# A change to a kernel

A Trainium2 kernel in Tile. Each change is traced through the code before it is run; then its result is given, and at the end why.

## The inputs

From the reference program:

~~~python
D_MODEL = 1024
BATCH = 1
SEQ = 512
DEPTH = 1
CHUNK = 64
MEM_LEN = 256
CONV_DIM = D_MODEL
CONV_WIDTH = 3
SB_HEADS = 16
SB_HEAD_DIM = 64
SB_DIM = SB_HEADS * SB_HEAD_DIM
SB_BLOCK = 128
X_HEADS = 4
X_HEAD_DIM = 256
X_DIM = X_HEADS * X_HEAD_DIM
N_BRANCH = 3
D_FF = 4 * D_MODEL
EPS = 1e-6
IN_SPLITS = [CONV_DIM, CONV_DIM, CONV_DIM, SB_DIM, SB_DIM, SB_DIM, X_DIM, N_BRANCH * D_MODEL]
IN_COLS = int(sum(IN_SPLITS))
DEPTH_2 = 2
HEAD_DIM = 64
H_A = D_MODEL // (2 * HEAD_DIM)
A_PREV_CHUNKS = 8
MAX_REL_DIST = 256
H_B = D_MODEL // (2 * HEAD_DIM)
H_B_KV = H_B // 4
B_WINDOW = 128
B_PREV_CHUNKS = B_WINDOW // CHUNK
ATTN_PROJ = 3 * H_A * HEAD_DIM + H_B * HEAD_DIM + 2 * H_B_KV * HEAD_DIM
D_INNER = 2 * D_MODEL
SSM_HEAD_DIM = 64
SSM_HEADS = D_INNER // SSM_HEAD_DIM
SSM_GROUPS = 4
SSM_STATE = 128
SSM_CONV = 4
SSD_CHUNK = 64
SSM_CONV_CH = D_INNER + 2 * SSM_GROUPS * SSM_STATE
SSM_PROJ = D_INNER + SSM_CONV_CH + SSM_HEADS
FFN_CONV = 3
def setup_inputs(seed=0):
    out = dict(first_inputs(seed))
    for name, value in second_inputs(seed + 1).items():
        if name != "x":
            out[name + "_2"] = value
    return out
def setup_inputs(seed=0):
    import zlib
    import numpy as np
    out = dict(_drawn_inputs(seed))
    spreads = {}
    factors = {'g_mem': 8.0,
     'q_norm_g': 8.0,
     'k_norm_g': 8.0,
     'g_mlp': 2.67,
     'relpos_table_2': 114.864,
     'q_norm_a_2': 26.733,
     'k_norm_a_2': 25.725,
     'q_norm_b_2': 25.92,
     'k_norm_b_2': 27.817,
     'sinks_2': 7.637,
     'ssm_conv_b_2': 20.656,
     'ffn_conv_b_2': 32.77,
     'norm_ffn_2': 8.0,
     'ssm_a_log_2': 25.368,
     'ssm_d_2': 26.99,
     'ssm_norm_2': 43.091,
     'ssm_dt_bias_2': 6.883}
    for name, (base, spread) in spreads.items():
        noise = np.random.default_rng([zlib.crc32(name.encode()), seed]).standard_normal(out[name].shape)
        drawn = base * np.exp(spread * noise) if base else spread * noise
        out[name] = __import__('jax').numpy.asarray(drawn.astype(out[name].dtype))
    for name, factor in factors.items():
        out[name] = (out[name] * factor).astype(out[name].dtype)
    return out
~~~

## The kernel

This version passes the check below. Parts that the changes do not touch are left out, as marked.

~~~python
import heapq
from contextlib import ExitStack
import concourse.bass as bass
import concourse.tile as tile
from concourse import mybir
from concourse._compat import with_exitstack
from concourse.masks import make_identity
F32 = mybir.dt.float32
F32R = mybir.dt.float32r
AF = mybir.ActivationFunctionType
ALU = mybir.AluOpType
AX = mybir.AxisListType
# ... lines 13 to 16 left out
NT = 4
D = 1024
KD = 8
# ... lines 20 to 33 left out
TABLES = {AF.Exp: "exp", AF.Ln: "exp", AF.Silu: "silu", AF.Sigmoid: "sigmoid"}
COLS = {}
_n = 0
for _name, _w in (
    ("gmem", 8), ("gmix", 8), ("gmlp", 8), ("gm0", 8), ("gm1", 8), ("gf0", 8), ("gf1", 8),
    ("conv", 24), ("fcw0", 66), ("fcw1", 66), ("fcb0", 22), ("fcb1", 22), ("scw", 96), ("scb", 24),
    ("xqg", 2), ("xkg", 2), ("qag", 1), ("kag", 1), ("qbg", 1), ("kbg", 1), ("sink", 8),
# ... lines 41 to 45 left out
class Job:
    def __init__(self, pieces, nk, nc, run, pre=None):
# ... lines 48 to 51 left out
        self.pre = pre
        self.speed = 0.6
        self.source = None
        self.after = None
# ... lines 56 to 58 left out
def kernel_body(ctx: ExitStack, tc: tile.TileContext, ins: dict, out: bass.AP, parts=(1, 2, 3, 4, 5)):
# ... lines 60 to 65 left out
    class pe:
        @staticmethod
        def matmul(o, lhsT, rhs, **kw):
            n = rhs.free_size()
            now[0] += max(n / 2400.0 + 0.003, 0.108) if rhs.dtype == F32R else max(n / 600.0, 0.2)
            nc.tensor.matmul(o, lhsT=lhsT, rhs=rhs, **kw)
# ... lines 72 to 75 left out
    class Engine:
        def __init__(self, real, fixed, rate, chained=False):
            self.real = real
            self.fixed = fixed
            self.rate = rate
            self.chained = chained
            self.free = 0.0
            self.table = None
        def __getattr__(self, name):
            fn = getattr(self.real, name)
            if name in ("dma_start", "preload_act_table_set"):
                return fn
            def call(*args, **kw):
                o = kw["out"] if "out" in kw else args[0]
                t = max(self.free, now[0], done[0] if self.chained else 0.0)
                table = TABLES.get(kw.get("func"))
                if table and table != self.table:
# ... lines 93 to 99 stand in the diff
    act = Engine(nc.scalar, 0.16, 1400.0)
    dve = Engine(nc.vector, 0.13, 960.0)
    pool = Engine(nc.gpsimd, 0.25, 500.0, True)
    def lighter(a, b, more):
        return b if max(b.free, now[0]) + more < a.free else a
    def spawn(gen, delay=0.0):
        count[0] += 1
        heapq.heappush(tasks, (now[0] + delay, count[0], gen))
    def step():
        ready, n, gen = heapq.heappop(tasks)
# ... lines 110 to 119 left out
    cp = ctx.enter_context(tc.tile_pool(name="const", bufs=1))
    wp = ctx.enter_context(tc.tile_pool(name="w", bufs=1))
    up = ctx.enter_context(tc.tile_pool(name="u8", bufs=14))
# ... lines 123 to 138 left out
    def bank(tag, nm="p"):
        while not room(tag):
# ... lines 141 to 148 left out
        freed[tag].append(max(done[0], now[0]))
    def hand_over():
        live["g"] -= 1
        live["t"] += 1
    def u8(nm, dt=F32):
        return up.tile([128, 2048], dt, tag="u8", name=nm)
    def t2(nm, dt=F32, n=512):
        return tp.tile([128, n], dt, tag="t2", name=nm)
    def small(nm, n=8):
        return sm.tile([128, n], F32, tag=f"s{n}", name=nm)
    def r3(ap, a):
# ... lines 160 to 167 stand in the diff
    ident = cp.tile([128, 128], F32, tag="ident", name="ident")
    cmask = cp.tile([128, 128], F32, tag="cmask", name="cmask")
    smask = cp.tile([128, 128], F32, tag="smask", name="smask")
    mhalf = cp.tile([128, 8], F32, tag="mhalf", name="mhalf")
    onesf = cp.tile([128, 128], F32, tag="onesf", name="onesf")
    one = cp.tile([128, 1], F32, tag="one", name="one")
    halves = cp.tile([128, 2], F32, tag="halves", name="halves")
    cols = cp.tile([128, NCOLS], F32, tag="cols", name="cols")
    def col(name, i=0, n=1):
        return cols[:, COLS[name] + i:COLS[name] + i + n]
    def setup_consts():
# ... lines 179 to 181 left out
        for i in range(2):
            dve.memset(halves[64 * i:64 * i + 64, i:i + 1], 1.0)
            dve.memset(halves[64 - 64 * i:128 - 64 * i, i:i + 1], 0.0)
# ... lines 185 to 191 left out
    def pump():
        while tasks and tasks[0][0] <= now[0]:
            step()
    def drain():
        while tasks:
            step()
    def until(ready):
        limit = now[0] + 500.0
        while not ready():
# ... lines 201 to 205 left out
    def vacant():
        while not room("t"):
            yield 0.3
    class Flow:
# ... lines 210 to 215 left out
        def stages(self, n, fns):
            for k, (fn, g) in enumerate(zip(fns, self.gaps)):
                when = getattr(fn, "when", None)
                while self.at[k] < n or not room(*getattr(fn, "need", ("t", 0))) or (when and not when()):
# ... lines 220 to 223 left out
        def run(self, units):
            while units:
                while self.count - self.at[-1] >= self.cap:
                    yield 0.3
                spawn(self.stages(self.count, units.pop(0)))
# ... lines 229 to 234 left out
    def load(i):
        if i >= len(jobs) or i in raws or jobs[i].pieces is None:
# ... lines 237 to 239 left out
        for lo, hi, ap in j.pieces:
            sp.dma_start(out=r[:, :, lo:hi], in_=ap.rearrange("(k p) c -> p k c", p=128))
        raws[i] = r
    late = []
    def split_hi(i, c):
        j = jobs[i]
        if c == 0:
            for n in (i, i + 1):
                if n < len(jobs) and jobs[n].ahead is not None:
                    jobs[n].ahead()
                    jobs[n].ahead = None
            if j.prefetch is not None:
                j.prefetch(i)
            load(i)
            load(next((n for n in range(i + 1, len(jobs)) if jobs[n].pieces is not None), i))
# ... lines 255 to 260 left out
        if j.after is not None:
# ... lines 262 to 265 left out
    def split_lo():
        while late:
            late.pop(0)()
    class W:
        def __init__(self, i):
            self.i = i
        def get(self, k, c0, c1):
            j = jobs[self.i]
            kq = max(1, 512 // j.nc)
            h, l = split[self.i][k // kq]
            o = (k % kq) * j.nc
            return h[:, o + c0:o + c1], l[:, o + c0:o + c1]
# ... lines 278 to 280 left out
    def run_jobs():
        chunks = [(i, c) for i, j in enumerate(jobs) for c in range(max(1, j.nk * j.nc // 512))]
        st = {"n": 0, "used": 0}
        def more(limit, upto=None):
            while limit > 0 and st["n"] < len(chunks):
                i, c = chunks[st["n"]]
                if upto is not None and i > upto:
                    return
                if upto is None and st["used"] - freed_chunks[0] >= WB:
# ... lines 290 to 295 left out
        for i, j in enumerate(jobs):
            if j.pre is not None:
                j.pre()
# ... lines 299 to 312 left out
    def mm3(ps, sh, sl, mh, ml, first, last):
        pe.matmul(ps, lhsT=sh, rhs=mh, start=first, stop=False)
        pe.matmul(ps, lhsT=sh, rhs=ml, start=False, stop=False)
        pe.matmul(ps, lhsT=sl, rhs=mh, start=False, stop=last)
    class Feat:
# ... lines 318 to 324 left out
        def part(self, i):
            if i not in self.parts:
                self.parts[i] = (u8(f"{self.nm}h{i}", F32R), u8(f"{self.nm}l{i}", F32R))
            return self.parts[i]
        def at(self, k, a=0, b=None):
            b = self.n if b is None else b
# ... lines 331 to 333 left out
        def mark(self, k, a=0, b=None):
            for t in range(a, self.n if b is None else b, 128):
                self.got.add((k, t))
        def ready(self, k, a, b):
            return all((k, t) in self.got for t in range(a, b, 128))
        def rd(self, k, a=0, b=None):
            b = self.n if b is None else b
# ... lines 341 to 344 left out
        def put(self, k, src, a=0, b=None, tag=None):
            if len(src.shape) == 3:
# ... lines 347 to 350 left out
                if self.gain:
                    y = r3(t2("xg"), 4)
                    dve.tensor_tensor(out=y, in0=src, in1=col(self.gain, k, 4).rearrange("p (q o) -> p q o", o=1)
# ... lines 354 to 369 left out
    def jobA(wap, c0, X, evac, width=256, pieces=None, pre=None, between=None):
        nf = (width + 127) // 128
        def run(w):
            quota[0] = 2
            x = X()
            ps = {}
            def part(ft, ks):
# ... lines 377 to 379 left out
                for k in ks:
                    wh, wl = w.get(k, ft * 128, ft * 128 + m)
                    xh, xl = x.rd(k)
                    mm3(ps[ft][0:m], wh, wl, xh, xl, k == 0, k == KD - 1)
            lo, hi = range(0, 4), range(4, KD)
            if between is None:
                for ft in range(nf):
                    for k in range(0, KD, 2):
                        part(ft, range(k, k + 2))
                        if k + 2 == KD:
# ... lines 390 to 392 left out
            else:
                part(0, lo)
                yield
                part(1, lo)
                yield
                yield
                part(0, hi)
# ... lines 400 to 403 left out
                part(1, hi)
# ... lines 405 to 408 left out
        if pieces is None:
            pieces = [(0, width, wap[:, c0:c0 + width])]
        jobs.append(Job(pieces, KD, width, run, pre))
    def jobB(wap, r0, nk, c0, X, k0, state, first, last, evac, ntt=NT, width=512, pre=None):
        def run(w):
            x = X()
            quota[0] = ntt if first and not last else 2
            for tt in range(ntt):
                if first:
                    state[tt] = bank("g", "gb")
                ps = state[tt][:, 0:width]
                for k in range(nk):
                    wh, wl = w.get(k, 0, width)
                    xh, xl = x.rd(k0 + k, tt * 128, tt * 128 + 128)
                    mm3(ps, xh, xl, wh, wl, first and k == 0, last and k == nk - 1)
# ... lines 424 to 430 left out
        jobs.append(Job([(0, width, wap[r0:r0 + nk * 128, c0:c0 + width])], nk, width, run, pre))
        if ntt < NT:
            jobs[-1].speed = 1
    def projB(wap, r0, nk, c0, X, evac, ntt=NT, pre=None, k0=0, cut=None, mid=None):
        state = {}
        n = 0
        for m in cut or [4] * (nk // 4):
            jobB(wap, r0 + n * 128, m, c0, X, k0 + n, state, n == 0, n + m == nk, evac, ntt, 512,
                 pre if n == 0 else mid)
            n += m
# ... lines 441 to 450 left out
    def scaled_add(ps, scale, tt, half):
        xa = x_half(tt, half)
        dve.scalar_tensor_tensor(out=xa, in0=ps, scalar=scale[:, tt:tt + 1], in1=xa, op0=ALU.mult, op1=ALU.add)
# ... lines 454 to 517 left out
    def seven(wap, r0, nk, H, scale):
# ... lines 519 to 524 left out
        def get(nm, i, j):
            if nm not in R:
                R[nm] = u8("b" + nm)
            sp.dma_start(out=r3(R[nm][:, 0:w], hk), in_=dram(i, j))
        def add(nm, i, j):
# ... lines 530 to 564 left out
        after = (add("0", 1, 2), None, add("0", 2, 2), add("1", 1, 2), add("0", 2, 1), None, None)
# ... lines 566 to 615 left out
    def normer(holder, gain, row):
# ... lines 617 to 629 left out
        def scale(tt):
# ... lines 631 to 667 left out
        if tt not in holder["got"]:
# ... lines 669 to 680 left out
    def first_block():
# ... lines 682 to 743 left out
        def head_norm_T(ps, tt, half, dst, gname, rs=None):
# ... lines 745 to 749 left out
            for i in range(2):
                j = t2("hj")
                act.activation(out=j[:, 0:256], in_=ps[:, i * 256:(i + 1) * 256], func=AF.Square, scale=sc,
                               accum_out=ms[:, i:i + 1])
# ... lines 754 to 787 left out
        def v_evac(half):
            def evac(tt, ps):
                if 0 not in vM:
                    vM[0] = u8("vM")
                act.activation(out=vM[0][:, tt * 1024 + half * 512:tt * 1024 + half * 512 + 512], in_=ps,
                               func=AF.Copy, scale=mrs(tt))
            return evac
        def q_evac(half):
            def evac(tt, ps):
                if half not in qT:
                    qT[half] = u8("qT")
                spawn(head_norm_T(ps, tt, half, qT[half], "xqg"))
# ... lines 800 to 802 left out
        for half in range(2):
            projB(ins["w_mem_kv"], 0, KD, half * 512, lambda: M["m"], k_evac(half), ntt=2)
        for half in range(2):
            projB(ins["w_mem_kv"], 0, KD, D + half * 512, lambda: M["m"], v_evac(half), ntt=2)
        jobs[0].pre = start
        for half in range(2):
            projB(w_in, 0, KD, 6 * D + half * 512, lambda: H["h"], q_evac(half), pre=drain if half == 0 else None)
        def cross_units():
            st["ox"] = Feat("ox", KD)
            units = []
            for h in range(4):
                pT = {}
                for tt in range(4):
                    c = {}
                    def s0(h=h, tt=tt, c=c):
# ... lines 818 to 824 left out
                        dve.tensor_reduce(out=m, in_=S, axis=AX.X, op=ALU.max, negate=True)
                        c["s"] = (S, m)
                    def s0b(c=c):
                        S, m = c["s"]
                        e = t2("xe")
                        den = small("xd", 1)
                        act.activation(out=e[:, 0:256], in_=S, func=AF.Exp, bias=m, accum_out=den)
                        rel("t")
                        c["e"], c["d"] = e, den
                    def s0c(c=c):
                        e, den = c["e"], c["d"]
                        dve.reciprocal(out=den, in_=den)
                        dve.tensor_scalar(out=e[:, 0:256], in0=e[:, 0:256], scalar1=den, scalar2=None, op0=ALU.mult)
# ... lines 838 to 846 left out
                    def s2(h=h, tt=tt, c=c, pT=pT):
                        if tt != 3:
                            return
                        for d in range(2):
# ... lines 851 to 854 left out
                            spawn(st["ox"].put(2 * h + d, ps, tag="t"))
# ... lines 856 to 860 left out
        def sv_evac(half):
            def evac(tt, ps):
                if half not in v:
                    v[half] = u8(f"v{half}")
                act.copy(v[half][:, tt * 512:(tt + 1) * 512], ps)
            return evac
        def start_cross():
            drain()
            act.preload_act_table_set("natural_log_exp_and_others")
            spawn(cross_units())
        for half in range(2):
            projB(w_in, 0, KD, 5 * D + half * 512, lambda: H["h"], sv_evac(half),
                  pre=start_cross if half == 0 else None)
        qk = {}
        def qk_evac(which, p0):
            def evac(ft, ps):
                p = p0 + ft
                if which == 0:
                    if ft == 0:
                        qk[p0] = u8("qk")
                    qk[p] = qk[p0]
                dst = qk[p][:, (which * 2 + ft) * 512:(which * 2 + ft + 1) * 512]
                if which == 0:
                    act.activation(out=dst, in_=ps, func=AF.Copy, scale=0.125)
                else:
                    act.copy(dst, ps)
                    if ft == 1:
                        spawn(sb.run(sb_units(p0)), 1.5)
            return evac
        def sb_units(p0):
            units = []
            for p in (p0, p0 + 1):
                for tt in range(4):
                    c = {}
                    n = (tt + 1) * 128
                    for g in range(2):
# ... lines 897 to 900 left out
                        def sz(p=p, tt=tt, g=g, c=c):
                            if g == 0:
                                i = p % 2
                                c["q"] = by_head(qk[p][:, i * 512 + tt * 128:i * 512 + tt * 128 + 128])
# ... lines 905 to 912 left out
                        def s1(g=g, c=c):
                            z, e = c[g]
                            act.activation(out=e, in_=e, func=AF.Exp)
                            act.activation(out=e, in_=e, func=AF.Ln, bias=one)
# ... lines 917 to 926 left out
                        def s2b(g=g, c=c, hide=hide):
                            act.activation(out=c[g], in_=c[g], func=AF.Exp)
# ... lines 929 to 937 left out
                        def s4(p=p, tt=tt, g=g, c=c):
# ... lines 939 to 948 left out
                            if "osb" not in st:
                                st["osb"] = Feat("osb", KD)
                            spawn(st["osb"].put(p, ps[:, 0:128], tt * 128, tt * 128 + 128, "t"))
# ... lines 952 to 971 left out
        def conv_evac(which, k0):
            def evac(ft, ps):
# ... lines 974 to 978 left out
                elif which == 1:
# ... lines 980 to 982 left out
                    w = [col("conv", 3 * k + i) for i in range(3)]
                    dve.tensor_scalar(out=y, in0=u, scalar1=w[2], scalar2=None, op0=ALU.mult)
                    dve.scalar_tensor_tensor(out=y[:, 1:], in0=u[:, 0:511], scalar=w[1], in1=y[:, 1:],
                                             op0=ALU.mult, op1=ALU.add)
                    dve.scalar_tensor_tensor(out=y[:, 2:], in0=u[:, 0:510], scalar=w[0], in1=y[:, 2:],
                                             op0=ALU.mult, op1=ALU.add)
                    cv["y", k] = y
                else:
                    if k == 0:
                        st["cv"] = Feat("cv", KD)
                    y = cv.pop(("y", k))
                    dve.tensor_mul(y, ps, y)
                    spawn(st["cv"].put(k, y), 0.8)
# ... lines 996 to 1000 left out
        def gate_evac(k0, br):
            def evac(ft, ps):
                k = k0 + ft
                if br == 2:
                    if k % 4 == 0:
                        mg[k // 4] = u8("mg")
# ... lines 1007 to 1015 left out
        def out_evac(k0, br):
            def evac(ft, ps):
# ... lines 1018 to 1021 left out
                pool.tensor_tensor(out=m, in0=m, in1=g, op=ALU.add)
                if br == 0:
                    if k == 0:
                        st["mh"] = Feat("mh", KD)
                    spawn(st["mh"].put(k, m), 2.0)
            return evac
        for i in range(4):
            jobA(w_in, 9 * D + i * 256, lambda: H["h"], gate_evac(2 * i, 2), pre=drain if i == 0 else None)
# ... lines 1030 to 1038 left out
        G = {}
        for half in range(2):
            projB(ins["w_out"], 0, KD, half * 512, lambda: st["mh"], residual(half), pre=load_x if half == 0 else None)
        F = {}
        def up_evac(g, k0):
            def evac(ft, ps):
                if k0 + ft == 0:
                    F[g] = Hidden("ff", KD) if g < 3 else Feat("ff", KD)
# ... lines 1047 to 1050 left out
                def rest():
# ... lines 1052 to 1056 left out
                    F[g].got.add(("r", k0 + ft))
                    yield
                spawn(rest(), 0.8)
            return evac
        def up(g, i, pre=None):
            jobA(ins["w_up"], g * 1024 + i * 256, lambda: G["h"], up_evac(g, 2 * i),
                 between=(lambda: None) if g == 0 and i == 0 else None, pre=pre)
        def down(g):
            return seven(ins["w_down"], g * 1024, KD, lambda: F[g], lambda sign: G["by token"](sign, 2))
# ... lines 1066 to 1068 left out
            p = down(g)
            jobs.append(p[0])
            for i, ps in enumerate((p[1:3], p[3:5], p[5:7], ())):
                up(g + 1, i, (lambda g=g: F[g + 1].work()) if i == 3 and g < 2 else None)
                jobs.extend(ps)
        for half in range(2):
            projB(ins["w_down"], 3 * 1024, KD, half * 512, lambda: F[3],
                  residual(half, True, lambda: G["by token"](1, 2)),
                  pre=(lambda: hooks.update(x=hooks["next1"])) if half == 0 else None)
    def attn(G):
        w = ins["attn_w_in_2"]
# ... lines 1080 to 1087 stand in the diff
            rs = rs_of(G, tt)
            sc = small("asc", 1)
            dve.tensor_scalar(out=sc, in0=rs, scalar1=0.125, scalar2=None, op0=ALU.mult)
            act.activation(out=sq[:, 0:n], in_=src, func=AF.Square, scale=sc)
            yield HN[0]
            ms = small("am", 8)
            dve.tensor_reduce(out=ms[:, 0:nh], in_=r3(sq[:, 0:n], nh), axis=AX.X, op=ALU.add)
            r = rstd_of(ms[:, 0:nh], nh, "ar")
            yield HN[1]
            dve.tensor_scalar(out=r, in0=r, scalar1=rs, scalar2=None, op0=ALU.mult)
            y = t2("ay")
# ... lines 1099 to 1113 left out
            act.activation(out=r3(dst[:, 0:np_ * 512], np_)[:, :, tt * 128:tt * 128 + 128],
                           in_=r3(ps[:, 0:np_ * 128], np_), func=AF.Copy, scale=col(gname))
            rel("t")
            S[key, tt] = True
        def ev_norm(key, gname):
            def evac(tt, ps):
                if key not in S:
                    S[key] = u8(key)
                spawn(head_norm(ps, 8, S[key], tt, gname, False, key))
# ... lines 1123 to 1125 left out
        def ev_va(tt, ps):
            if "va" not in S:
                S["va"] = u8("va")
            act.activation(out=S["va"][:, tt * 512:(tt + 1) * 512], in_=ps, func=AF.Copy, scale=rs_of(G, tt))
            S["va", tt] = True
        def ev_kvb(tt, ps):
            if "kb" not in S:
                S["kb"] = u8("kbT")
                S["vb"] = t2("vb")
            act.activation(out=S["vb"][:, tt * 128:(tt + 1) * 128], in_=ps[:, 128:256], func=AF.Copy,
                           scale=rs_of(G, tt))
            S["vb", tt] = True
            spawn(head_norm(ps[:, 0:128], 2, S["kb"], tt, "kbg", True, "kb"))
            pump()
            return True
        def units_of(kind):
            units = []
            for tt in range(NT):
                for pr in range(4):
                    c = {}
                    n = (tt + 1) * 128 if kind == "a" else min(256, (tt + 1) * 128)
                    nb = n // 128
                    t0 = tt + 1 - nb
# ... lines 1149 to 1155 stand in the diff
                            S_ = bank("t", "as")[:, 0:n]
                            e = t2("ae")[:, 0:n]
                            m = small("sm", 1)
                            if kind == "a":
                                if tt == 1 and h == 0:
                                    load_bias(0)
                                k = S["ka"][:, pr * 512:pr * 512 + n]
                                pe.matmul(S_, lhsT=q, rhs=k, start=True, stop=True)
                                far = max(0, n - 256)
# ... lines 1165 to 1187 stand in the diff
                                act.activation(out=se, in_=col("sink", 2 * pr + g), func=AF.Exp, bias=m)
                            c[g] = (e, den, se)
                        def s2(c=c, g=g):
                            e, den, se = c[g]
# ... lines 1192 to 1198 stand in the diff
                            for j in range(nb):
                                pe.transpose(ps[:, j * 128:(j + 1) * 128], c[g][:, j * 128:(j + 1) * 128], ident)
                            p = t2("apT")
                            act.copy(p[:, 0:n], ps[:, 0:n])
                            rel("t")
                            c["p", g] = p
                        def s4(pr=pr, tt=tt, c=c, g=g, nb=nb, t0=t0):
                            if g == 0:
                                return
                            assert ("v" + kind, tt) in S
                            ps = bank("t", "ao")
                            for j in range(nb):
                                for i in range(2):
                                    h = 2 * pr + i
                                    o = (t0 + j) * 512 + h * 64 if kind == "a" else (t0 + j) * 128 + (pr // 2) * 64
                                    vv = S["va" if kind == "a" else "vb"][:, o:o + 64]
# ... lines 1215 to 1217 left out
                            if "o" not in oT:
                                oT["o"] = Feat("oT", KD)
                            spawn(oT["o"].put(pr + (4 if kind == "b" else 0), ps[:, 0:128], tt * 128, tt * 128 + 128, "t"))
                        s0.need, s3.need, s4.need = ("t", 1), ("t", 1), ("t", g)
                        sz.when = lambda tt=tt: ("q" + kind, tt) in S and ("k" + kind, tt) in S
                        if kind == "a":
                            sz.when = lambda tt=tt: ("qa", tt) in S and ("bias", 1) in S
                            s4.when = lambda: "va end" in S
                        units.append((sz, s0, s1, s2, s3, s4))
            return units
        X = lambda: G["h"]
# ... lines 1229 to 1234 stand in the diff
            spawn(Flow(LA[0:5] + (0,), LA[5], LA[6]).run(units_of("b") + units_of("a")), 5.0)
        jobB(w, 0, KD, 2048, X, 0, {}, True, True, ev_kvb, width=256, pre=load_rel)
# ... lines 1237 to 1243 stand in the diff
            jobB(wo, 512, 4, half * 512, O, 4, {}, True, True, residual(half, False), pre=va_end)
        for half in range(2):
            jobB(wo, 0, 4, half * 512, O, 0, {}, True, True, residual(half),
                 pre=(lambda: hooks.update(x=hooks["next2"])) if half == 0 else None)
    def conv_silu(ps, R, taps, bias, dst, done):
        g = t2("fg")
        dve.tensor_mul(g, ps, R)
        y = t2("fy") if dst is None else dst
        dve.tensor_scalar(out=y, in0=g, scalar1=taps[-1], scalar2=None, op0=ALU.mult)
        for s in range(1, len(taps)):
            dve.scalar_tensor_tensor(out=y[:, s:], in0=g[:, 0:512 - s], scalar=taps[-1 - s], in1=y[:, s:],
                                     op0=ALU.mult, op1=ALU.add)
        yield CS[0]
        act.activation(out=y, in_=y, func=AF.Silu, bias=bias)
        yield CS[1]
        done(y)
    def conv_ffn(layer, G, nxt):
        w = ins["ffn_w_in_2"][layer]
        wo = ins["ffn_w_out_2"][layer]
        F = {}
        gt = {}
        def gate_evac(k0):
            def evac(ft, ps):
# ... lines 1267 to 1269 left out
                spawn(conv_silu(ps, G["R"], [col(f"fcw{layer}", 3 * k + i) for i in range(3)],
                                col(f"fcb{layer}", k), None, done))
                pump()
            return evac
        def up_evac(k0, g, base):
            def evac(ft, ps):
# ... lines 1276 to 1280 left out
                if g == 2:
                    dve.tensor_mul(y, ps, y)
                    spawn(F[g].put(k - base, y), 0.9)
                    return
                dve.tensor_mul(F[g].slot(k - base), ps, y)
                F[g].got.add(("r", k - base))
            return evac
        groups = ((0, 8), (8, 8), (16, 6))
        X = lambda: G["h"]
        p = []
        for g, (base, n) in enumerate(groups):
            if p:
                jobs.append(p.pop(0))
            for i in range(n // 2):
                k0 = base + 2 * i
                jobA(w, k0 * 128, X, gate_evac(k0), between=between(G) if k0 == 0 else None)
                jobs.extend(p[0:1])
                jobA(w, FF2 + k0 * 128, X, up_evac(k0, g, base),
                     pre=(lambda g=g: F[g].work()) if i == n // 2 - 1 and g < 2 else None)
# ... lines 1300 to 1305 left out
        for half in range(2):
            projB(wo, 16 * 128, 6, half * 512, lambda: F[2], residual(half, True, lambda: G["by token"](1, 1)),
                  cut=[2, 4], pre=(lambda: hooks.update(x=hooks[nxt])) if half == 0 else None)
    def ssm(G):
        w = ins["ssm_w_in_2"]
        wo = ins["ssm_w_out_2"]
        X = lambda: G["h"]
        S = {}
        acs_dram = dp.tile([32, 512], F32, tag="acs", name="acs_dram")
        tot_dram = dp.tile([128], F32, tag="tot", name="tot_dram")
        tok = cp.tile([128, 4, 4, 32], F32, tag="tok", name="tok")
        DT, AC, WJ, EL = 0, 1, 2, 3
        def dt_evac(ft, ps):
            spawn(dt_task(ps))
            pump()
        def dt_task(ps):
# ... lines 1322 to 1336 left out
            dve.tensor_tensor(out=tt4(x), in0=tt4(x),
                              in1=col("dtb", 0, 32).rearrange("p (o h) -> p o h", o=1).to_broadcast([128, 4, 32]),
                              op=ALU.add)
            dve.scalar_tensor_tensor(out=e, in0=x, scalar=-1.0, in1=x, op0=ALU.mult, op1=ALU.max)
            yield 1.5
            act.activation(out=e, in_=e, func=AF.Exp, scale=-1.0)
            a = small("acol", 32)
            act.activation(out=a, in_=col("alog", 0, 32), func=AF.Exp)
            yield 1.2
            dve.tensor_scalar(out=r, in0=e, scalar1=2.0, scalar2=None, op0=ALU.add)
# ... lines 1347 to 1352 left out
            for c in reversed(cs[:-1]):
                dve.scalar_tensor_tensor(out=p, in0=p, scalar=c, in1=r, op0=ALU.add, op1=ALU.mult)
            dve.scalar_tensor_tensor(out=p, in0=p, scalar=1.0, in1=e, op0=ALU.add, op1=ALU.mult)
            yield 2.0
            dve.tensor_scalar(out=x, in0=x, scalar1=0.0, scalar2=None, op0=ALU.max)
            dve.scalar_tensor_tensor(out=tok[:, DT].rearrange("p j h -> p (j h)"), in0=p, scalar=2.0, in1=x,
                                     op0=ALU.mult, op1=ALU.add)
# ... lines 1360 to 1368 left out
            for j in range(4):
                s = slice(j * 128, (j + 1) * 128)
                dve.tensor_tensor_scan(out=acs[q, s], data0=one[q].to_broadcast([32, 128]), data1=p3[q, s],
                                       initial=0.0, op0=ALU.mult, op1=ALU.add)
# ... lines 1373 to 1389 left out
            S["et"] = cp.tile([128, 4, 32], F32, tag="et", name="et")
            for dst, src in ((tok[:, WJ], d), (tok[:, EL], tok[:, AC].rearrange("p j h -> p (j h)")), (S["et"], tb)):
                act.activation(out=dst.rearrange("p j h -> p (j h)"), in_=src, func=AF.Exp)
            yield
        def x_evac(g, f0):
            def evac(ft, ps):
                k = f0 + ft
                ch = g * 4 + k
                if k == 0:
                    S["x", g] = u8("sx")
                def done(y):
                    spawn(rest(y), 0.8)
# ... lines 1402 to 1410 left out
                spawn(conv_silu(ps, G["R"], [col("scw", 4 * ch + i) for i in range(4)], col("scb", ch), None, done))
                pump()
                if k == 3:
                    spawn(ssd_units(g), SD_START[g])
            return evac
        def bc_evac(g):
            def evac(ft, ps):
                ch = 16 + 4 * ft + g
                if ft == 0:
                    S["bc", g] = u8("bc")
                bcT = S["bc", g]
                def done(y):
                    if ft == 1:
                        spawn(rest(), 0.8)
# ... lines 1425 to 1443 left out
                spawn(conv_silu(ps, G["R"], [col("scw", 4 * ch + i) for i in range(4)], col("scb", ch),
# ... lines 1445 to 1447 left out
        def z_evac(g):
            def evac(tt, ps):
                if tt == 0:
                    S["z", g] = u8("sz")
                act.activation(out=S["z", g][:, tt * 512:(tt + 1) * 512], in_=ps, func=AF.Silu,
                               scale=rs_of(G, tt))
# ... lines 1454 to 1457 left out
        def ssd_units(g):
# ... lines 1459 to 1461 left out
            for tt in range(4):
# ... lines 1463 to 1472 left out
                def prep(tt=tt, c=c):
# ... lines 1474 to 1477 left out
                    for i in range(2):
                        for h in range(4):
                            m = c["m", i][:, h * 128:(h + 1) * 128]
                            k = 8 * g + 4 * i + h
                            act.activation(out=m, in_=m, func=AF.Relu, scale=-1.0, bias=tok[:, AC, tt, k:k + 1])
                def decay(tt=tt, c=c):
                    for i in range(2):
                        act.activation(out=c["m", i], in_=c["m", i], func=AF.Exp, scale=-1.0)
                def mask(tt=tt, c=c):
                    x = S["x", g][:, tt * 512:(tt + 1) * 512]
                    y = t2("y")
                    pool.tensor_tensor(out=r3(y, 8), in0=r3(x, 8), in1=bc8(col("dskip", 8 * g, 8)), op=ALU.mult)
# ... lines 1490 to 1547 left out
                def scale(tt=tt, c=c):
# ... lines 1549 to 1574 left out
        def outp(g, last):
            def pre():
# ... lines 1577 to 1579 left out
            for half in range(2):
                projB(wo, g * 512, 4, half * 512, lambda: S["yT", g], residual(half, last),
                      pre=pre if half == 0 else None)
# ... lines 1583 to 1654 left out
    ], axis=1))
# ... lines 1656 to 1680 left out
~~~

## The check

Each version is built for the chip and then run in the instruction-level simulator with its race detector on. The run must end, and the outputs must be finite and agree with the reference within bounds. A version can fail by a data race, a semaphore race, a deadlock, NaN or inf, wrong values, a read of memory that it has not written, or a refusal by the build. The simulator fills memory that was never written with NaN and refuses most reads of bytes that still belong to an earlier tile. Tile gives a tile its slot at its first write; tiles of one tag take their slots in the order in which the code first writes them, while other ready work may be reordered; a deadlock over slots is found when the kernel is built.

## Change 1, to the kernel above

~~~diff
--- before.py
+++ after.py
@@ -93,7 +93,7 @@
                     self.table = table
                     t += 1.3
                 n = o.free_size() / (2 if name == "tensor_scalar" else 1)
-                self.free = t + self.fixed + n / self.rate
+                self.free = t + self.fixed + n / self.rate + (1.4 if kw.get("op") == ALU.pow and n == 8 else 0.0)
                 done[0] = max(done[0], self.free)
                 return fn(*args, **kw)
             return call
@@ -160,8 +160,16 @@
         return ap.rearrange("p (a b) -> p a b", a=a)
     def f(ap):
         return ap.bitcast(F32)
-    def by_head(q):
+    def by_head(q, fast=False):
         z = qp.tile([128, 256], F32, tag="qz", name="qz")
+        if fast:
+            for g in range(2):
+                o, h = z[:, g * 128:(g + 1) * 128], halves[:, g:g + 1]
+                if lighter(dve, act, 0.0) is act:
+                    act.activation(out=o, in_=q, func=AF.Copy, scale=h)
+                else:
+                    dve.tensor_scalar(out=o, in0=q, scalar1=h, scalar2=None, op0=ALU.mult)
+            return z
         pool.tensor_tensor(out=r3(z, 2), in0=q.rearrange("p (o t) -> p o t", o=1).to_broadcast([128, 2, 128]),
                            in1=halves.rearrange("p (g o) -> p g o", o=1).to_broadcast([128, 2, 128]), op=ALU.mult)
         return z
@@ -1080,8 +1088,21 @@
         S = {}
         oT = {}
         relB = cp.tile([128, 256], F32, tag="relB", name="relB")
+        def less(e, s, bias, first, m):
+            dve.tensor_tensor_reduce(out=e, in0=s, in1=bias, scale=-1.0, scalar=first, op0=ALU.add, op1=ALU.min,
+                                     accum_out=m)
         def load_rel():
             act.dma_start(out=relB, in_=ins["relB"])
+            S["b left"] = 32
+            S["sink"] = cp.tile([128, 8], F32, tag="nsink", name="nsink")
+            S["relB"] = u8("relB8")
+            def heads():
+                dve.tensor_scalar(out=S["sink"], in0=col("sink", 0, 8), scalar1=-1.0, scalar2=None, op0=ALU.mult)
+                for h in range(8):
+                    act.activation(out=S["relB"][:, h * 256:(h + 1) * 256], in_=relB, func=AF.Copy,
+                                   scale=2.0 ** -(h + 1))
+                    yield 0.6
+            spawn(heads(), 4.0)
         def head_norm(src, nh, dst, tt, gname, dup, key):
             n = nh * 64
             sq = t2("sq")
@@ -1149,7 +1170,7 @@
                     for g in range(2):
                         def sz(pr=pr, tt=tt, c=c, g=g):
                             if g == 0:
-                                c["q"] = by_head(S["q" + kind][:, pr * 512 + tt * 128:pr * 512 + tt * 128 + 128])
+                                c["q"] = by_head(S["q" + kind][:, pr * 512 + tt * 128:pr * 512 + tt * 128 + 128], True)
                         def s0(pr=pr, tt=tt, c=c, g=g, n=n, t0=t0):
                             h = 2 * pr + g
                             q = c["q"][:, g * 128:(g + 1) * 128]
@@ -1165,23 +1186,19 @@
                                 for lo, hi, i in ((0, far, 0), (far, n, 1)):
                                     if lo < hi:
                                         o = h * 256 + 256 - hi + lo
-                                        dve.tensor_tensor(out=e[:, lo:hi], in0=S_[:, lo:hi],
-                                                          in1=S["bias", i][:, o:o + hi - lo], op=ALU.add)
-                                dve.tensor_reduce(out=m, in_=e, axis=AX.X, op=ALU.max, negate=True)
+                                        less(e[:, lo:hi], S_[:, lo:hi], S["bias", i][:, o:o + hi - lo],
+                                             m if lo > 0 else 3e38, m)
                             else:
                                 o = (pr // 2) * 512 + t0 * 128
                                 pe.matmul(S_, lhsT=q, rhs=S["kb"][:, o:o + n], start=True, stop=True)
-                                dve.scalar_tensor_tensor(out=e, in0=relB[:, 256 - n:256], scalar=2.0 ** -(h + 1),
-                                                         in1=S_, op0=ALU.mult, op1=ALU.add)
-                                dve.tensor_reduce(out=m, in_=e, axis=AX.X, op=ALU.max)
-                                dve.tensor_scalar(out=m, in0=m, scalar1=col("sink", h), scalar2=-1.0,
-                                                  op0=ALU.max, op1=ALU.mult)
+                                less(e, S_, S["relB"][:, h * 256 + 256 - n:h * 256 + 256], S["sink"][:, h:h + 1], m)
+                                S["b left"] -= 1
                             rel("t")
                             c[g] = (e, m)
                         def s1(pr=pr, c=c, g=g):
                             e, m = c[g]
                             den = small("sd", 1)
-                            act.activation(out=e, in_=e, func=AF.Exp, bias=m, accum_out=den)
+                            act.activation(out=e, in_=e, func=AF.Exp, scale=-1.0, bias=m, accum_out=den)
                             se = None
                             if kind == "b":
                                 se = small("se", 1)
@@ -1192,7 +1209,10 @@
                             if se is not None:
                                 dve.tensor_add(den, den, se)
                             dve.reciprocal(out=den, in_=den)
-                            dve.tensor_scalar(out=e, in0=e, scalar1=den, scalar2=None, op0=ALU.mult)
+                            if lighter(dve, act, 0.3) is act:
+                                act.activation(out=e, in_=e, func=AF.Copy, scale=den)
+                            else:
+                                dve.tensor_scalar(out=e, in0=e, scalar1=den, scalar2=None, op0=ALU.mult)
                             c[g] = e
                         def s3(c=c, g=g, n=n, nb=nb):
                             ps = bank("t", "ap")
@@ -1229,6 +1249,11 @@
         def load_bias(i):
             S["bias", i] = u8("bias")
             sp.dma_start(out=r3(S["bias", i], 8), in_=ins["skew"][:, :, i * 256:(i + 1) * 256])
+        def near_bias():
+            while S["b left"]:
+                yield 0.3
+            load_bias(1)
+            yield
         def va_end():
             S["va end"] = True
         def start():
@@ -1237,7 +1262,7 @@
         projB(w, 0, KD, 1536, X, ev_norm("qb", "qbg"), mid=start)
         projB(w, 0, KD, 512, X, ev_norm("ka", "kag"))
         projB(w, 0, KD, 0, X, ev_norm("qa", "qag"))
-        projB(w, 0, KD, 1024, X, ev_va, pre=lambda: load_bias(1))
+        projB(w, 0, KD, 1024, X, ev_va, pre=lambda: spawn(near_bias()))
         wo = ins["attn_w_out_2"]
         O = lambda: oT["o"]
         for half in range(2):
~~~

### Trace

1. Hunks in order.
 - Cost model: 1.4 added to `self.free` for a call with `op` equal to pow and n equal to 8. No instruction is edited.
 - `by_head`: a `fast` path that writes the two halves of the `qz` tile by ACT or DVE.
 - `attn`: a helper `less`. `load_rel` gains `S["b left"]`, an [128,8] const tile `nsink`, a u8 tile `relB8`, and a spawned writer `heads`.
 - `sz`: passes True.
 - `s0`: an add and a max become `less`, and `m` and `e` change sign.
 - `s1`: `scale=-1.0`.
 - `s2`: the normalisation may go to ACT.
 - `near_bias`: `load_bias(1)` is deferred until 32 b scores are done.
 - `pre` of the va projection: spawns it.

2. Cost model. The term changes `self.free`, hence `done`, `freed` and the choices made by `lighter`. These steer trace order and, through `lighter`, whether ACT or DVE runs an operation. Tile derives its semaphores from the traced accesses, so data order is unaffected as long as each read is still traced after its write. PSUM room is counted from `freed`, but a bank still waits on the real release. What moves is when generators run and which engine `lighter` picks, so later steps must hold under shifted timing.

3. `by_head` fast. For g=0, `o = z[:, 0:128]` and `h = halves[:, 0:1]`; for g=1, `z[:, 128:256]` and `halves[:, 1:2]`. `halves` gets 1.0 in rows 0–63 of column 0 and 64–127 of column 1, with zeros elsewhere, as before. The old broadcast multiply gave z[:, g, t] = q[t]·halves[g], the same values. `activation(... func=AF.Copy, scale=h)` takes a [128,1] scale, which the Trainium skill's ScalarE page allows as a pointer operand. All 256 columns are written in both branches, so the matmul reads no unwritten part. Two engines may write the halves; Tile tracks both writers for the reader.

4. Sign algebra of `less`. It asks for `op0=ALU.add`, `scale=-1.0`, `op1=ALU.min`, with an initial `scalar`. Read as e = -(s+bias) and m = min(first, min e), this gives m = -max(s+bias). The old code had e = s+bias and m = -max. In `s1`, exp(-1·e + m) = exp(s+bias-max), equal to before. Whether the scale applies to the sum or only to one operand is not printed and the Trainium skill does not say; the operand order and the consumer agree with the sum.

5. Kind a, splits. For tt=0, n=128 and far=0: the pair (0,0) is skipped, and (0,128,1) has lo=0, so `first` is 3e38. For tt=2, n=384 and far=128: (0,128,0) starts from 3e38 and writes m; (128,384,1) has lo>0 and starts from m. For tt=3, far=256, same shape. So m is never read before its write, and the second call folds the first. Does reading `m` as the scalar while it is `accum_out` clobber it? The accumulator leaves as a separate, later accumulator read (VectorE page), so the start value is taken first. The write-then-read across the two DVE calls is a same-engine dependency the Trainium skill says needs a semaphore; both accesses are named operands, so Tile puts the wait.

6. Kind b. The old m was -max(max e, sink). The new start value is `S["sink"][:, h:h+1]`, filled with sink·(-1), so m = min(-max, -sink), the same number. `se = exp(sink + m)` is unchanged and still correct. The bias slice `h*256 + 256 - n : h*256 + 256`: for h=0, n=128 it is columns 128–255; for h=7, n=256 it is 1792–2047, the last column of 2048. It holds relB·2^-(h+1), exactly the factor applied before. The `less` inputs are one PSUM tensor and one SBUF tensor, which respects the limit of one PSUM tensor input for VectorE.

7. Who writes `S["relB"]` and `S["sink"]` before the first read? `heads` is spawned with delay 4.0 and yields 0.6 eight times, so its last write is traced about 8.2 modelled microseconds after `load_rel`. The kvb job issues 4·8·3 = 96 matmuls of 256 columns at about 0.11, some 10.5. The b Flow is spawned by `mid=start`, which runs after half of the first qb projection (48 matmuls at about 0.216, 10 more), with 5.0 further delay, and `sz.when` also needs `("qb", tt)`. Reads are thus traced more than 10 after the writes, and the task heap is ordered by time. The 1.4 term does not close that gap. `relB` itself is loaded by `act.dma_start` in `load_rel`, traced before `heads` reads it.

8. The counter. `S["b left"] = 32` is set in the `pre` of the first attn job. `units_of("b")` makes 4 tt × 4 pr × 2 g = 32 units, one `s0` each, and only the b branch decrements. It goes 32 → 31 at the first, 16 after the middle, 0 after unit 32. `near_bias` then ends its loop.

9. Can the wait close a cycle in trace order? The b units precede the a units in one Flow. Their `sz.when` needs only qb and kb, and s4 asserts vb, written by the earliest job. None needs va or bias 1. So the 32 scores finish, `load_bias(1)` runs, and `("bias", 1) in S` frees the a units. Their s4 then waits for `"va end"`, as before. No arrow points back.

10. u8 slots, 14 in all. The activation's two hi/lo parts of `h` take 4 (KD=8, four k per part, hi and lo, per `Feat.part`); kb, qb, ka, qa, relB8 take 5; the b half of oT takes 2: 11. va makes 12 and bias 1 makes 13 even if relB8 were still held. But bias 1 is traced after relB8's last reader, so that slot is free then without needing anything newer. bias 0 at tt=1 makes 14 with nothing released, while the kb, qb and relB8 readers are already traced. The a half of oT needs 2 more, first written after `va end`, when h's readers are all traced. Whether residual or other tiles also hold u8 slots lies in left-out lines.

11. Could the sp queue block? `load_bias(1)` sits on sp among the weight loads, and its slot wait could stall weights behind it. By step 10 its slot depends on tiles whose readers come earlier, with relB8 released by scores that need no later weights. On the printed lines no stalled weight feeds its release.

12. relB8's first write comes from ACT early in attn. If it waits for a slot, it waits on readers from the preceding block, traced earlier. ACT is in order, and those readers are matmuls already issued. That closes.

13. `s2`: `activation(out=e, in_=e, func=AF.Copy, scale=den)` is in place, same shape, with den from `reciprocal`. The three-way tuple is unpacked as before. `nsink` adds 32 bytes per partition before padding; the space total cannot be formed.

14. Weighing. No fault was found. The riskiest new access is the read of `S["relB"]` in the b scores, closed by `spawn(heads(), 4.0)` against `mid=start` with its 5.0 delay. The next is the extra u8 slot, closed by bias 1 being traced after `S["b left"]` reaches 0. Remaining doubt rests on the unseen meaning of `scale` in `tensor_tensor_reduce` and unseen slot users. Forecast: the version passes.

Verdict before the run: it passes the check (chance of passing: 75 in 100).

### Result

The version passed the check. It also gave the right result on a Trainium2 chip.

## Why change 1 passed

A near version produced NaN or inf:

~~~text
NonfiniteError: dt.float32@ae_11132_set:[[512, 128], [1, 128]]_acted has 4888 nonfinite elements, 29.833984375%
~~~

From that version to this one (the hunks that bear on the fault; 6 others are left out):

~~~diff
--- before.py
+++ after.py
@@ -1081,6 +1089,19 @@
         oT = {}
         relB = cp.tile([128, 256], F32, tag="relB", name="relB")
+        def less(e, s, bias, first, m):
+            dve.tensor_tensor_reduce(out=e, in0=s, in1=bias, scale=-1.0, scalar=first, op0=ALU.add, op1=ALU.min,
+                                     accum_out=m)
         def load_rel():
             act.dma_start(out=relB, in_=ins["relB"])
+            S["b left"] = 32
+            S["sink"] = cp.tile([128, 8], F32, tag="nsink", name="nsink")
+            S["relB"] = u8("relB8")
+            def heads():
+                dve.tensor_scalar(out=S["sink"], in0=col("sink", 0, 8), scalar1=-1.0, scalar2=None, op0=ALU.mult)
+                for h in range(8):
+                    act.activation(out=S["relB"][:, h * 256:(h + 1) * 256], in_=relB, func=AF.Copy,
+                                   scale=2.0 ** -(h + 1))
+                    yield 0.6
+            spawn(heads(), 4.0)
         def head_norm(src, nh, dst, tt, gname, dup, key):
             n = nh * 64
@@ -1166,14 +1187,11 @@
                                     if lo < hi:
                                         o = h * 256 + 256 - hi + lo
-                                        dve.tensor_tensor_reduce(out=e[:, lo:hi], in0=S_[:, lo:hi],
-                                                          in1=S["bias", i][:, o:o + hi - lo], scale=-1.0, scalar=3e38 if i==0 or far==0 else m, op0=ALU.add, op1=ALU.min, accum_out=m)
+                                        less(e[:, lo:hi], S_[:, lo:hi], S["bias", i][:, o:o + hi - lo],
+                                             m if lo > 0 else 3e38, m)
                             else:
                                 o = (pr // 2) * 512 + t0 * 128
                                 pe.matmul(S_, lhsT=q, rhs=S["kb"][:, o:o + n], start=True, stop=True)
-                                dve.scalar_tensor_tensor(out=e, in0=relB[:, 256 - n:256], scalar=2.0 ** -(h + 1),
-                                                         in1=S_, op0=ALU.mult, op1=ALU.add)
-                                dve.tensor_reduce(out=m, in_=e, axis=AX.X, op=ALU.max)
-                                dve.tensor_scalar(out=m, in0=m, scalar1=col("sink", h), scalar2=-1.0,
-                                                  op0=ALU.max, op1=ALU.mult)
+                                less(e, S_, S["relB"][:, h * 256 + 256 - n:h * 256 + 256], S["sink"][:, h:h + 1], m)
+                                S["b left"] -= 1
                             rel("t")
                             c[g] = (e, m)
@@ -1181,5 +1199,5 @@
                             e, m = c[g]
                             den = small("sd", 1)
-                            act.activation(out=e, in_=e, func=AF.Exp, bias=m, accum_out=den)
+                            act.activation(out=e, in_=e, func=AF.Exp, scale=-1.0, bias=m, accum_out=den)
                             se = None
                             if kind == "b":
~~~

The most fragile point is the sign of `e`. `less` passes `scale=-1.0` with `op1=ALU.min`, so a kind "a" tile now holds -(score + bias), while `m` stays -max as before. The only later use that depends on the sign is the `Exp` in `s1`, and it now carries `scale=-1.0`, giving exp(score + bias - max), at most 1.

The near version already wrote `tensor_tensor_reduce(... scale=-1.0 ...)` for kind "a" but kept `act.activation(out=e, in_=e, func=AF.Exp, bias=m, accum_out=den)`. It therefore computed exp(-(score + bias) - max), which overflows where score + bias is far below zero.

The message names an `ae` tile after an activation, access `[[512, 128], [1, 128]]`, with 4888 of 16384 elements nonfinite. That shape is n = 128, so tt = 0. It fits either kind, but kind "b" in the near version still held positive scores with the matching `Exp`, so kind "a" is likely. The start values of the minimum agree in both versions: `3e38 if i==0 or far==0 else m` picks the same as `m if lo > 0 else 3e38`.

Because `s1` serves both kinds, the added scale also required kind "b" to be negated; the passing version does this with `less` and the sink times -1.0. The deciding rule, that producer and consumer must share a sign, comes from the code; the ScalarE page gives func(scale * in + bias).

The trace in hindsight. Step 4 decided it: it follows the sign from `less` into the `Exp` and finds the same exponential as before; step 6 does the same for the sink.

Step 1 is false where it says "`m` and `e` change sign": only `e` does; `m` was -max before and after, as steps 4 and 6 have it.

The run settles step 4's doubt whether `scale` covers the whole sum, for the values tested, and the slot doubt of steps 10 to 12, since the build found no deadlock. Step 12's "those readers are matmuls already issued" and step 2's account of PSUM room rest on left-out lines. Step 14 ranked the `relB8` read as riskiest, though the near run shows the sign pairing was the place that broke.

To carry over. When a change negates a score tile so that a fused add and minimum can give -max, check that every later `Exp` on that tile, for every kind of unit sharing that code, takes the matching scale of -1.0.
